# Two-layer trunk with differential attention, gated linear recurrence and gated MLP

A Trainium2 kernel in Tile, and a series of changes to it. Each change is traced through the code, then its result is given.

The kernel streams the four projection weights as 400 units of sixteen 128 by 128 blocks. The `sync` queue loads each unit into one of three `raw` slots, ScalarE rounds it to a float32r high part `hi`, VectorE subtracts to get the low part `lo`, and TensorE multiplies both against activations split the same way. `next_blocks` counts blocks, and `defer` and `steps` place the elementwise work of the recurrence, attention and MLP at fixed block counts between the matmuls. Under `tc.manual_schedule()` each engine receives its instructions in the order written, while semaphores and slot waits are generated from the tiles that each instruction touches. The first four units are interleaved with the loads of `x` in slices of one feature, so `first_groups` can start before the whole input has arrived.

## The inputs

The reference program's inputs, by name, type and shape:

~~~text
x: float32 [1, 256, 2048]
positions: int32 [1, 256]
attn_norm: float32 [2, 2048]
w_in: float32 [2, 2048, 5120]
lambda_q1: float32 [2, 64]
lambda_k1: float32 [2, 64]
lambda_q2: float32 [2, 64]
lambda_k2: float32 [2, 64]
subln: float32 [2, 128]
lru_conv_w: float32 [2, 4, 1024]
lru_conv_b: float32 [2, 1024]
gate_a_w: float32 [2, 8, 128, 128]
gate_a_b: float32 [2, 8, 128]
gate_x_w: float32 [2, 8, 128, 128]
gate_x_b: float32 [2, 8, 128]
lru_lambda: float32 [2, 1024]
lru_norm: float32 [2, 1024]
w_out: float32 [2, 2048, 2048]
mlp_norm: float32 [2, 2048]
w_up: float32 [2, 2048, 12288]
ffn_conv_w: float32 [2, 3, 12288]
ffn_conv_b: float32 [2, 12288]
w_down: float32 [2, 6144, 2048]
final_norm: float32 [2048]
~~~

## The kernel

This version passes the check below.

~~~python
import math
from contextlib import ExitStack
import concourse.bass as bass
import concourse.tile as tile
from concourse import mybir
from concourse._compat import with_exitstack
F32 = mybir.dt.float32
F32R = mybir.dt.float32r
I32 = mybir.dt.int32
AF = mybir.ActivationFunctionType
ALU = mybir.AluOpType
AX = mybir.AxisListType
P = 128
D_MODEL = 2048
SEQ = 256
DEPTH = 2
HEADS = 8
QK_DIM = 64
V_DIM = 128
LRU = 1024
LT = LRU // P
D_FF = 6144
EPS = 1e-6
KD = D_MODEL // P
NPAIR = KD // 2
NPH = D_FF // P // 2
UB = 16
U_IN = 40
U_OUT = 16
U_UP = 96
U_DN = 48
U_LAYER = U_IN + U_OUT + U_UP + U_DN
C_AN, C_MN, C_SUB, C_LCW, C_LCB = 0, 16, 32, 33, 65
C_GB, C_LAM, C_LN, C_FCW, C_FCB = 73, 89, 97, 105, 393
C_LAYER = 489
C_FN = DEPTH * C_LAYER
C_ALL = C_FN + 16
K_ID, K_MASK, K_INVF, K_SIGN, K_ALL = 0, 128, 256, 257, 258
LAM_INIT = [0.8 - 0.6 * math.exp(-0.3 * l) for l in range(DEPTH)]
TWO_PI = 2.0 * math.pi
C1 = 6.28125
C2 = 0.001934051513671875
C3 = TWO_PI - C1 - C2
MAGIC = 12582912.0
PI_LO = 3.1415925
SB = 8
FIRST = 4
FIRST_LEAD = 4
HI_LEAD = 3
LO_LEAD = 2
RAW_BUFS = 3
HI_BUFS = 5
LO_BUFS = 4
@with_exitstack
def trunk_kernel(ctx: ExitStack, tc: tile.TileContext, w, x, gains, pos, cst, kc, lamv, gw, out):
    nc = tc.nc
    pe, act, dve, pool, sync = nc.tensor, nc.scalar, nc.vector, nc.gpsimd, nc.sync
    const = ctx.enter_context(tc.tile_pool(name="const", bufs=1))
    rawp = ctx.enter_context(tc.tile_pool(name="raw", bufs=RAW_BUFS))
    hip = ctx.enter_context(tc.tile_pool(name="hi", bufs=HI_BUFS))
    lop = ctx.enter_context(tc.tile_pool(name="lo", bufs=LO_BUFS))
    xhp = ctx.enter_context(tc.tile_pool(name="xh", bufs=KD))
    actp = ctx.enter_context(tc.tile_pool(name="actp", bufs=24))
    t2 = ctx.enter_context(tc.tile_pool(name="t2", bufs=7))
    t1 = ctx.enter_context(tc.tile_pool(name="t1", bufs=8))
    rp = ctx.enter_context(tc.tile_pool(name="rp", bufs=1))
    sm = ctx.enter_context(tc.tile_pool(name="sm", bufs=16))
    ps_main = ctx.enter_context(tc.tile_pool(name="ps_main", bufs=3, space=bass.MemoryType.PSUM))
    ps_sc = ctx.enter_context(tc.tile_pool(name="ps_sc", bufs=1, space=bass.MemoryType.PSUM))
    ps_t = ctx.enter_context(tc.tile_pool(name="ps_t", bufs=3, space=bass.MemoryType.PSUM))
    def tmp2(name):
        return t2.tile([P, 2, SEQ + 2], F32, tag="t2", name=name)[:, :, 0:SEQ]
    def tmp1(name, n=SEQ):
        return t1.tile([P, SEQ + 3], F32, tag="t1", name=name)[:, 0:n]
    def small(name, n):
        return sm.tile([P, 16], F32, tag="sm", name=name)[:, 0:n]
    gain_sb = const.tile([P, 2 * KD], F32, name="gain_sb")
    cst_sb = const.tile([P, C_ALL], F32, name="cst_sb")
    kc_sb = const.tile([P, K_ALL], F32, name="kc_sb")
    lam_sb = t2.tile([P, 2, SEQ + 2], F32, tag="t2", name="lam_sb").rearrange("p a b -> p (a b)")[
        :, 0:DEPTH * 4 * QK_DIM
    ]
    pos_sb = t1.tile([P, SEQ], I32, tag="ti1", name="pos_sb", bufs=1)
    gw_sb = const.tile([P, 2 * LT, P], F32, name="gw_sb")
    x_sb = [const.tile([P, 2, SEQ], F32, name=f"x{i}") for i in range(NPAIR)]
    cos_sb = const.tile([P, SEQ], F32, name="cos_sb")
    sin_sb = const.tile([P, SEQ], F32, name="sin_sb")
    ones = const.tile([P, 1], F32, name="ones")
    mones = const.tile([P, 1], F32, name="mones")
    mhalf = const.tile([P, 2], F32, name="mhalf")
    hb_sb = const.tile([P, DEPTH, 2 * LT], F32, name="hb_sb")
    sp2_sb = const.tile([P, DEPTH, LT], F32, name="sp2_sb")
    gsub_sb = const.tile([P, DEPTH], F32, name="gsub_sb")
    nlam_sb = const.tile([P, DEPTH], F32, name="nlam_sb")
    ident = kc_sb[:, K_ID:K_ID + P]
    def ccol(l, c, n=1):
        return cst_sb[:, l * C_LAYER + c:l * C_LAYER + c + n]
    raw_t, hi_t, lo_t = {}, {}, {}
    n_units = DEPTH * U_LAYER
    state = {"load": 0, "hi": 0, "lo": 0, "blk": 0, "seq": 0, "ready": 0}
    def load_to(u):
        while state["load"] <= min(u, n_units - 1):
            v = state["load"]
            raw_t[v] = rawp.tile([P, UB * P], F32, tag="raw", name=f"raw{v}")
            sync.dma_start(out=raw_t[v], in_=w[v])
            state["load"] += 1
    n_split = n_units * UB // SB
    def raw_part(v):
        ru, part = divmod(v, UB // SB)
        return raw_t[ru][:, part * SB * P:(part + 1) * SB * P]
    def hi_to(u):
        while state["hi"] <= min(u, n_split - 1):
            v = state["hi"]
            hi_t[v] = hip.tile([P, SB * P], F32R, tag="hi", name=f"hi{v}")
            act.activation(out=hi_t[v], in_=raw_part(v), func=AF.Copy)
            state["hi"] += 1
    def lo_to(u):
        while state["lo"] <= min(u, n_split - 1):
            v = state["lo"]
            lo_t[v] = lop.tile([P, SB * P], F32R, tag="lo", name=f"lo{v}")
            dve.tensor_tensor(out=lo_t[v], in0=raw_part(v), in1=hi_t[v].bitcast(F32), op=ALU.subtract)
            if (v + 1) % (UB // SB) == 0:
                raw_t.pop(v // (UB // SB))
            state["lo"] += 1
    deferred = []
    def defer(n, fn):
        state["seq"] += 1
        deferred.append((state["blk"] + n, state["seq"], fn))
    def steps(*pairs):
        for n, fn in pairs:
            defer(n, fn)
    def run_due(everything=False):
        while True:
            due = [d for d in deferred if everything or d[0] <= state["blk"]]
            if not due:
                return
            d = min(due, key=lambda e: e[0])
            deferred.remove(d)
            d[2]()
    def next_blocks(n):
        b = state["blk"]
        u, s = divmod(b, SB)
        if s == 0:
            hi_t.pop(u - 1, None)
            lo_t.pop(u - 1, None)
            lo_to(u)
            if state["ready"] * SB >= FIRST * KD:
                hi_to(u + HI_LEAD)
        elif s == SB // 2:
            lo_to(u + LO_LEAD)
            load_to(min(state["lo"], state["ready"]) // (UB // SB) + RAW_BUFS - 1)
        run_due()
        state["blk"] += n
        return hi_t[u][:, s * P:(s + n) * P], lo_t[u][:, s * P:(s + n) * P]
    def group(dst, table, keys, wide=True):
        last = len(keys) - 1
        for i, key in enumerate(keys):
            wh, wl = next_blocks(1)
            block(dst, wh, wl, table[key], i == 0, i == last, wide)
    def block(dst, wh, wl, o, first, last, wide):
        if wide:
            pe.matmul(out=dst, lhsT=wh, rhs=o.rearrange("p a b -> p (a b)"), start=first, stop=False)
        else:
            pe.matmul(out=dst, lhsT=wh, rhs=o[:, 0], start=first, stop=False)
            pe.matmul(out=dst, lhsT=wh, rhs=o[:, 1], start=False, stop=False)
        pe.matmul(out=dst[:, 0:SEQ], lhsT=wl, rhs=o[:, 0], start=False, stop=last)
    def evacuate(pb, dst):
        def second_half():
            act.activation(out=dst, in_=pb[:, SEQ:], func=AF.Copy)
        def first_half():
            dve.tensor_tensor(out=dst, in0=pb[:, 0:SEQ], in1=dst, op=ALU.add)
        steps((1, second_half), (3, first_half))
    def bank(name):
        return ps_main.tile([P, 512], F32, tag="main", name=name)
    def tbank(name, n=512):
        return ps_t.tile([P, 512], F32, tag="t", name=name)[:, 0:n]
    xh = {}
    def split_high(pool_, tag, name, src, scale):
        t = pool_.tile([P, 2, SEQ], F32R, tag=tag, name=name)
        act.activation(out=t[:, 0], in_=src, func=AF.Copy, scale=scale)
        return t
    def split_low(t, src, scale):
        dve.scalar_tensor_tensor(
            out=t[:, 1], in0=src, scalar=scale, in1=t[:, 0].bitcast(F32), op0=ALU.mult, op1=ALU.subtract
        )
    class Sums:
        def __init__(self, name, width):
            self.name, self.width, self.n = name, width, 0
        def add(self, sq):
            if self.n == 0:
                self.acc = rp.tile([P, 2, SEQ], F32, tag="acc", name=f"acc_{self.name}", bufs=1)
                pool.tensor_copy(out=self.acc, in_=sq)
            else:
                pool.tensor_tensor(out=self.acc, in0=self.acc, in1=sq, op=ALU.add)
            self.n += 1
        def fold(self):
            pool.tensor_tensor(out=self.acc[:, 0], in0=self.acc[:, 0], in1=self.acc[:, 1], op=ALU.add)
        def total(self):
            ps = tbank(f"ss_{self.name}", 2)
            for tb in range(2):
                pe.matmul(
                    out=ps[:, tb:tb + 1], lhsT=self.acc[:, 0, tb * P:(tb + 1) * P], rhs=ones, start=True, stop=True
                )
            self.column([ps[:, 0:1], ps[:, 1:2]])
        def column(self, sums):
            v = small(f"v_{self.name}", 2)
            for tb in range(2):
                dve.tensor_scalar(
                    out=v[:, tb:tb + 1], in0=sums[tb], scalar1=1.0 / self.width, scalar2=EPS, op0=ALU.mult, op1=ALU.add
                )
            self.col = rp.tile([P, 2], F32, tag=f"col_{self.name[0]}", name=f"col_{self.name}", bufs=2)
            pool.tensor_tensor(out=self.col, in0=v, in1=mhalf, op=ALU.pow)
        def spread(self):
            pb = tbank(f"rb_{self.name}", SEQ)
            for tb in range(2):
                pe.matmul(
                    out=pb[:, tb * P:(tb + 1) * P], lhsT=self.col[:, tb:tb + 1].to_broadcast([P, P]), rhs=ident,
                    start=True, stop=True,
                )
            return pb
        def to_row(self):
            pb = self.spread()
            self.row = rp.tile([P, SEQ], F32, tag=f"row_{self.name[0]}", name=f"row_{self.name}", bufs=1)
            act.activation(out=self.row, in_=pb, func=AF.Copy)
        def finish(self, start):
            steps((start, self.fold), (start + 5, self.total), (start + 14, self.to_row))
        def row2(self):
            return self.row.unsqueeze(1).to_broadcast([P, 2, SEQ])
    def setup_tables():
        work, rest = tmp2("turns"), tmp2("rest")
        ang, n = work[:, 0], work[:, 1]
        part = {0.0: rest[:, 0], 0.25: rest[:, 1]}
        def angle():
            dve.tensor_copy(out=n, in_=pos_sb)
            dve.tensor_scalar(out=ang, in0=n, scalar1=kc_sb[:, K_INVF:K_INVF + 1], scalar2=None, op0=ALU.mult)
        def turns(quarter):
            dve.tensor_scalar(out=n, in0=ang, scalar1=1.0 / TWO_PI, scalar2=quarter, op0=ALU.mult, op1=ALU.add)
            dve.tensor_scalar(out=n, in0=n, scalar1=MAGIC, scalar2=None, op0=ALU.add)
            dve.tensor_scalar(out=n, in0=n, scalar1=MAGIC, scalar2=None, op0=ALU.subtract)
        def reduced(quarter):
            f = part[quarter]
            dve.scalar_tensor_tensor(out=f, in0=n, scalar=-C1, in1=ang, op0=ALU.mult, op1=ALU.add)
            dve.scalar_tensor_tensor(out=f, in0=n, scalar=-C2, in1=f, op0=ALU.mult, op1=ALU.add)
            dve.scalar_tensor_tensor(out=f, in0=n, scalar=-C3, in1=f, op0=ALU.mult, op1=ALU.add)
        def bounded(quarter):
            f = part[quarter]
            dve.tensor_scalar(out=f, in0=f, scalar1=quarter * TWO_PI, scalar2=PI_LO, op0=ALU.add, op1=ALU.min)
            dve.tensor_scalar(out=f, in0=f, scalar1=-PI_LO, scalar2=None, op0=ALU.max)
        def sines():
            act.activation(out=sin_sb, in_=rest[:, 0], func=AF.Sin)
            act.activation(out=cos_sb, in_=rest[:, 1], func=AF.Sin)
        def signed():
            dve.tensor_scalar(
                out=sin_sb, in0=sin_sb, scalar1=kc_sb[:, K_SIGN:K_SIGN + 1], scalar2=None, op0=ALU.mult
            )
        steps(
            (0, angle), (18, lambda: turns(0.0)), (36, lambda: reduced(0.0)), (54, lambda: bounded(0.0)),
            (72, lambda: turns(0.25)), (90, lambda: reduced(0.25)), (108, lambda: bounded(0.25)), (120, sines),
            (130, signed),
        )
    def setup_decay():
        def both(c, n):
            return cst_sb[:, 0:DEPTH * C_LAYER].rearrange("p (l c) -> p l c", l=DEPTH)[:, :, c:c + n]
        def vec(name):
            return small(name, DEPTH * LT).rearrange("p (l c) -> p l c", l=DEPTH)
        lam = both(C_LAM, LT)
        e, z, z2, q = (vec(name) for name in ("e", "z", "z2", "q"))
        s = small("s", 2 * DEPTH)
        def exps():
            act.activation(out=e, in_=lam, func=AF.Abs)
            act.activation(out=e, in_=e, func=AF.Exp, scale=-1.0)
            pairs = lam_sb.rearrange("p (m t b) -> p m t b", t=2, b=QK_DIM)
            pr = tmp2("pr")[:, 0].rearrange("p (m b) -> p m b", b=QK_DIM)
            dve.tensor_tensor(out=pr, in0=pairs[:, :, 0], in1=pairs[:, :, 1], op=ALU.mult)
            dve.reduce_sum(out=s, in_=pr, axis=AX.X)
            act.activation(out=s, in_=s, func=AF.Exp)
        def argument():
            dve.tensor_scalar(out=z, in0=e, scalar1=2.0, scalar2=None, op0=ALU.add)
            dve.reciprocal(out=z, in_=z)
            dve.tensor_mul(out=z, in0=z, in1=e)
            dve.tensor_mul(out=z2, in0=z, in1=z)
            dve.tensor_scalar(out=q, in0=z2, scalar1=1.0 / 19.0, scalar2=None, op0=ALU.mult)
            for l in range(DEPTH):
                d = s[:, 2 * l:2 * l + 1]
                dve.tensor_tensor(out=d, in0=s[:, 2 * l + 1:2 * l + 2], in1=d, op=ALU.subtract)
                dve.tensor_scalar(
                    out=nlam_sb[:, l:l + 1], in0=d, scalar1=LAM_INIT[l], scalar2=None, op0=ALU.subtract
                )
        def terms(a, b):
            for i in range(a, b, -1):
                dve.scalar_tensor_tensor(
                    out=q, in0=q, scalar=1.0 / (2 * i + 1), in1=z2, op0=ALU.add, op1=ALU.mult
                )
        def close():
            dve.scalar_tensor_tensor(out=q, in0=q, scalar=1.0, in1=z, op0=ALU.add, op1=ALU.mult)
            dve.tensor_scalar(out=e, in0=lam, scalar1=-2.0, scalar2=0.0, op0=ALU.mult, op1=ALU.max)
            dve.scalar_tensor_tensor(out=sp2_sb, in0=q, scalar=4.0, in1=e, op0=ALU.mult, op1=ALU.add)
            dve.tensor_scalar(out=hb_sb, in0=both(C_GB, 2 * LT), scalar1=0.5, scalar2=None, op0=ALU.mult)
            for l in range(DEPTH):
                dve.tensor_scalar(
                    out=gsub_sb[:, l:l + 1], in0=ccol(l, C_SUB), scalar1=1.0 - LAM_INIT[l], scalar2=None,
                    op0=ALU.mult,
                )
        steps((0, exps), (6, argument), (12, lambda: terms(8, 4)), (16, lambda: terms(4, 0)), (20, close))
    mixed = {}
    pair = {}
    def lru_front(l, j, wait=None):
        xs = t1.tile([P, SEQ + 3], F32, tag="t1", name=f"xs{l}_{j}")
        pool.memset(xs[:, 0:3], 0.0)
        gs = tmp1(f"gs{l}_{j}")
        def scaled(sources):
            row = norms["n"].row
            dve.tensor_tensor(out=xs[:, 3:], in0=sources[0], in1=row, op=ALU.mult)
            dve.tensor_tensor(out=gs, in0=sources[1], in1=row, op=ALU.mult)
        cw = ccol(l, C_LCW + 4 * j, 4)
        if j % 2 == 0:
            for name in ("gl", "th", "bx"):
                pair[name] = actp.tile([P, 2, SEQ], F32, tag="a", name=f"{name}{l}_{j}")
        gl, th, bx = pair["gl"], pair["th"], pair["bx"]
        evacuations = xs[:, 3:], gs
        tr = th[:, j % 2]
        tl = {}
        def first_tap():
            xc = tl["xc"] = tmp1(f"xc{l}_{j}")
            act.activation(out=xc, in_=xs[:, 0:SEQ], func=AF.Identity, scale=cw[:, 0:1], bias=ccol(l, C_LCB + j))
            act.activation(out=gl[:, j % 2], in_=gs, func=AF.Gelu_apprx_tanh)
        def taps():
            xc = tl["xc"]
            for i in range(1, 4):
                dve.scalar_tensor_tensor(
                    out=xc, in0=xs[:, i:i + SEQ], scalar=cw[:, i:i + 1], in1=xc, op0=ALU.mult, op1=ALU.add
                )
        def gates():
            gp = tl["gp"] = tbank(f"gp{l}_{j}")
            for i in range(2):
                pe.matmul(
                    out=gp[:, i * SEQ:(i + 1) * SEQ], lhsT=gw_sb[:, i * LT + j], rhs=tl["xc"], start=True, stop=True
                )
        def tanhs():
            sp, gp = sp2_sb[:, l, j:j + 1], tl["gp"]
            ti = tl["ti"] = tmp1(f"ti{l}_{j}")
            act.activation(out=tr, in_=gp[:, 0:SEQ], func=AF.Tanh, scale=0.5, bias=hb_sb[:, l, j:j + 1])
            act.activation(
                out=ti, in_=gp[:, SEQ:], func=AF.Tanh, scale=0.5, bias=hb_sb[:, l, LT + j:LT + j + 1]
            )
            act.activation(out=tr, in_=tr, func=AF.Tanh, scale=sp, bias=sp)
        def gated():
            dve.scalar_tensor_tensor(out=bx[:, j % 2], in0=tl["ti"], scalar=1.0, in1=tl["xc"], op0=ALU.add, op1=ALU.mult)
            if j % 2:
                lru_back(l, j - 1, gl, th, bx)
        def start(pb=None):
            if pb is None:
                n, sources = wait, evacuations
            else:
                n, sources = 0, (pb[:, 0:SEQ], pb[:, SEQ:])
            steps(
                (n, lambda: scaled(sources)), (n + 2, first_tap), (n + 5, taps), (n + 24, gates), (n + 27, tanhs),
                (n + 31, gated),
            )
        return start if wait is None else (evacuations, start)
    def lru_back(l, j0, gl, th, bx):
        sq = tmp2(f"sq{l}_{j0}")
        u = tmp2(f"u{l}_{j0}")
        y = bx
        def root():
            act.activation(out=sq, in_=th, func=AF.Sqrt)
        def denominator():
            act.activation(out=u, in_=th, func=AF.Identity, bias=ones)
        def invert(i):
            dve.reciprocal(out=u[:, i], in_=u[:, i])
        def decay():
            act.activation(out=th, in_=u, func=AF.Identity, scale=2.0, bias=mones)
            dve.tensor_tensor(out=sq, in0=sq, in1=u, op=ALU.mult)
        def force():
            dve.tensor_tensor(out=bx, in0=sq, in1=bx, op=ALU.mult)
        def scans():
            for i in range(2):
                dve.tensor_tensor_scan(
                    out=u[:, i], data0=th[:, i], data1=bx[:, i], initial=0.0, op0=ALU.mult, op1=ALU.add
                )
        def gate():
            dve.tensor_tensor(out=y, in0=u, in1=gl, op=ALU.mult)
            pool.tensor_tensor(out=gl, in0=y, in1=y, op=ALU.mult)
            lru_sums[l].add(gl)
            lru_y[j0] = y
            if j0 == LT - 2:
                lru_sums[l].finish(18)
                for p in range(0, LT, 2):
                    lru_split(l, p, 36 + 5 * p)
        steps(
            (1, denominator), (3, lambda: invert(0)), (8, root), (10, lambda: invert(1)), (15, decay), (20, force), (24, scans),
            (28, gate),
        )
    lru_y = {}
    def lru_split(l, j0, start):
        parts = {}
        def scaled():
            y = lru_y[j0]
            dve.tensor_tensor(out=y, in0=y, in1=lru_sums[l].row2(), op=ALU.mult)
        def high():
            for i in range(2):
                parts[i] = split_high(actp, "a", f"ml{l}_{j0 + i}", lru_y[j0][:, i], ccol(l, C_LN + j0 + i))
        def low():
            y = lru_y.pop(j0)
            for i in range(2):
                split_low(parts[i], y[:, i], ccol(l, C_LN + j0 + i))
                mixed[HEADS + j0 + i] = parts[i]
        steps((start, scaled), (start + 3, high), (start + 7, low))
    lru_sums = {}
    SEG = ((0, P), (P, 3 * P))
    vals = {}
    def attention(l, h, tabs):
        qk = tmp2(f"qk{l}_{h}")
        rot = tmp2(f"rot{l}_{h}")
        cr, sr = (t.unsqueeze(1).to_broadcast([P, 2, SEQ]) for t in tabs)
        mx = small(f"mx{l}_{h}", 4).rearrange("p (q c) -> p q c", q=2)
        tot = small(f"tot{l}_{h}", 4).rearrange("p (q c) -> p q c", q=2)
        ss = small(f"oss{l}_{h}", 2)
        rs = small(f"ors{l}_{h}", 2)
        tl = {}
        quarters = [slice(qb * P, (qb + 1) * P) for qb in range(2)]
        def turns(pb):
            both = pb.rearrange("p (a b) -> p a b", a=2)
            dve.stream_shuffle(rot, both, [(i + 16) % 32 for i in range(32)])
            dve.tensor_tensor(out=qk, in0=both, in1=cr, op=ALU.mult)
        def rope():
            dve.tensor_tensor(out=rot, in0=rot, in1=sr, op=ALU.mult)
            dve.tensor_tensor(out=qk, in0=qk, in1=rot, op=ALU.add)
        def scores():
            s = tl["s"] = ps_sc.tile([P, 2, 512], F32, tag="sc", name=f"s{l}_{h}")
            for qb, (a, b) in enumerate(SEG):
                for c in range(2):
                    r = slice(c * QK_DIM, (c + 1) * QK_DIM)
                    pe.matmul(
                        out=s[:, c, a:b], lhsT=qk[r, 0, quarters[qb]], rhs=qk[r, 1, 0:(qb + 1) * P],
                        start=True, stop=True,
                    )
        def maxima():
            s = tl["s"]
            diag = s.rearrange("p c (b t) -> p c b t", b=2)[:, :, :, 0:P]
            mask = kc_sb[:, K_MASK:K_MASK + P].unsqueeze(1).unsqueeze(1).to_broadcast([P, 2, 2, P])
            dve.tensor_tensor(out=diag, in0=diag, in1=mask, op=ALU.add)
            for qb, (a, b) in enumerate(SEG):
                dve.reduce_max(out=mx[:, qb], in_=s[:, :, a:b], axis=AX.X)
            dve.tensor_scalar(out=mx, in0=mx, scalar1=-scale, scalar2=None, op0=ALU.mult)
        scale = QK_DIM ** -0.5
        def exps():
            s = tl["s"]
            tl["p"] = [
                actp.tile([P, 4 * P], F32, tag="a", name=f"pr{l}_{h}_{c}")[:, 0:3 * P] for c in range(2)
            ]
            for qb, (a, b) in enumerate(SEG):
                for c in range(2):
                    act.activation(
                        out=tl["p"][c][:, a:b], in_=s[:, c, a:b], func=AF.Exp, scale=scale, bias=mx[:, qb, c:c + 1],
                        accum_out=tot[:, qb, c:c + 1],
                    )
        def weights():
            dve.reciprocal(out=tot, in_=tot)
            dve.tensor_scalar(
                out=tot[:, :, 1], in0=tot[:, :, 1], scalar1=nlam_sb[:, l:l + 1], scalar2=None, op0=ALU.mult
            )
        def second():
            p1 = tl["p"][1]
            for qb, (a, b) in enumerate(SEG):
                act.activation(out=p1[:, a:b], in_=p1[:, a:b], func=AF.Copy, scale=tot[:, qb, 1:2])
        def difference():
            p0, p1 = tl["p"]
            for qb, (a, b) in enumerate(SEG):
                dve.scalar_tensor_tensor(
                    out=p0[:, a:b], in0=p0[:, a:b], scalar=tot[:, qb, 0:1], in1=p1[:, a:b],
                    op0=ALU.mult, op1=ALU.add,
                )
        def turn():
            tb = tl["tb"] = tbank(f"at{l}_{h}", 3 * P)
            for i in range(3):
                pe.transpose(out=tb[:, i * P:(i + 1) * P], in_=tl["p"][0][:, i * P:(i + 1) * P], identity=ident)
            tl.pop("p")
        def turned():
            tl["at"] = t2.tile([P, 4 * P + 4], F32, tag="t2", name=f"at_sb{l}_{h}")[:, 0:3 * P]
            act.activation(out=tl["at"], in_=tl["tb"], func=AF.Copy)
        def values():
            at, ob = tl["at"], tbank(f"ob{l}_{h}", 2 * P)
            g, c = divmod(h, 4)
            v = [vals[g, tb][:, c * P:(c + 1) * P] for tb in range(2)]
            pe.matmul(out=ob[:, 0:P], lhsT=at[:, 0:P], rhs=v[0], start=True, stop=True)
            pe.matmul(out=ob[:, P:], lhsT=at[:, P:2 * P], rhs=v[0], start=True, stop=False)
            pe.matmul(out=ob[:, P:], lhsT=at[:, 2 * P:], rhs=v[1], start=False, stop=True)
            tl["ob"] = ob
        def squares():
            o = tl["o"] = tmp1(f"o{l}_{h}")
            for qb, r in enumerate(quarters):
                act.activation(out=o[:, r], in_=tl["ob"][:, r], func=AF.Square, accum_out=ss[:, qb:qb + 1])
        def mean():
            dve.tensor_scalar(out=ss, in0=ss, scalar1=1.0 / V_DIM, scalar2=EPS, op0=ALU.mult, op1=ALU.add)
            pool.tensor_tensor(out=rs, in0=ss, in1=mhalf, op=ALU.pow)
        def normed():
            for qb, r in enumerate(quarters):
                act.activation(out=tl["o"][:, r], in_=tl["ob"][:, r], func=AF.Copy, scale=rs[:, qb:qb + 1])
        def back():
            tb = tl["tb"] = tbank(f"ot{l}_{h}", SEQ)
            for qb, r in enumerate(quarters):
                pe.transpose(out=tb[:, r], in_=tl["o"][:, r], identity=ident)
        def high():
            tl["m"] = split_high(actp, "a", f"ma{l}_{h}", tl["tb"], gsub_sb[:, l:l + 1])
        def low():
            split_low(tl["m"], tl["tb"], gsub_sb[:, l:l + 1])
            mixed[h] = tl["m"]
        def start(pb):
            steps(
                (1, lambda: turns(pb)), (5, rope), (16, scores), (19, maxima), (26, exps), (32, weights),
                (36, second), (39, difference), (51, turn), (54, turned), (62, values), (65, squares), (69, mean),
                (75, normed), (83, back), (86, high), (90, low),
            )
        return start
    hidden = {}
    def mlp_front(l, i):
        us = t2.tile([P, 2, SEQ + 2], F32, tag="t2", name=f"us{l}_{i}")
        pool.memset(us[:, :, 0:2], 0.0)
        def scaled(source):
            dve.tensor_tensor(out=us[:, :, 2:], in0=source, in1=norms["m"].row2(), op=ALU.mult)
        cc = tmp2(f"cc{l}_{i}")
        tiles = (i, 2 * NPH + i)
        t = actp.tile([P, 2, SEQ], F32R, tag="a", name=f"h{l}_{i}")
        def first_tap():
            for s, t in enumerate(tiles):
                act.activation(
                    out=cc[:, s], in_=us[:, s, 0:SEQ], func=AF.Identity, scale=ccol(l, C_FCW + 3 * t),
                    bias=ccol(l, C_FCB + t),
                )
        def taps(s):
            for j in range(1, 3):
                dve.scalar_tensor_tensor(
                    out=cc[:, s], in0=us[:, s, j:j + SEQ], scalar=ccol(l, C_FCW + 3 * tiles[s] + j), in1=cc[:, s],
                    op0=ALU.mult, op1=ALU.add,
                )
        def gelu():
            act.activation(out=cc[:, 0], in_=cc[:, 0], func=AF.Gelu_apprx_tanh)
        def close():
            dve.tensor_tensor(out=cc[:, 0], in0=cc[:, 0], in1=cc[:, 1], op=ALU.mult)
        def high():
            act.activation(out=t[:, 0], in_=cc[:, 0], func=AF.Copy)
        def low():
            dve.tensor_tensor(out=t[:, 1], in0=cc[:, 0], in1=t[:, 0].bitcast(F32), op=ALU.subtract)
            hidden[i] = t
        def start(pb=None):
            n, source = (5, us[:, :, 2:]) if pb is None else (0, pb.rearrange("p (a b) -> p a b", a=2))
            steps(
                (n, lambda: scaled(source)), (n + 2, first_tap), (n + 4, lambda: taps(0)), (n + 6, lambda: taps(1)),
                (n + 7, gelu), (n + 10, close), (n + 12, high), (n + 14, low),
            )
        return (us[:, 0, 2:], us[:, 1, 2:]), start
    def next_operand(k, gain, tag):
        xk = x_sb[k // 2][:, k % 2]
        xh[k] = split_high(xhp, "xh", f"xh{tag}_{k}", xk, gain)
        split_low(xh[k], xk, gain)
    def square_pair(i, sums):
        sq = tmp2(f"xq_{sums.name}_{i}")
        act.activation(out=sq, in_=x_sb[i], func=AF.Square)
        sums.add(sq)
    norms = {}
    features = range(KD)
    def narrow_pair(name, start):
        pb = bank(name)
        for s in range(2):
            group(pb[:, s * SEQ:(s + 1) * SEQ], xh, features, wide=False)
        start(pb)
    def wide_pair(name, made):
        evacuations, start = made
        for s in range(2):
            pb = bank(f"{name}_{s}")
            group(pb, xh, features)
            evacuate(pb, evacuations[s])
        start()
    def later_inputs():
        sync.dma_start(out=gw_sb, in_=gw[0])
        sync.dma_start(out=pos_sb, in_=pos[0].partition_broadcast(P))
    def first_groups():
        fronts = [lru_front(0, j, wait) for j, wait in ((0, 16), (1, 20))]
        sc = ps_sc.tile([P, 2, 512], F32, tag="sc", name="rb0_0")
        pb = [sc[:, 0], sc[:, 1], bank("rb0_1_0"), bank("rb0_1_1")]
        for i in range(NPAIR):
            defer(20 + 4 * i, lambda i=i: square_pair(i, norms["n"]))
        norms["n"].finish(62)
        defer(51, setup_decay)
        state["hi"] = state["lo"] = FIRST * KD // SB
        defer(38, later_inputs)
        for k in range(KD + FIRST_LEAD):
            if k < KD:
                v, part = divmod(k * FIRST, SB)
                cols = slice(part * P, (part + FIRST) * P)
                if part == 0:
                    hi_t[v] = hip.tile([P, SB * P], F32R, tag="hi", name=f"hi{v}")
                    lo_t[v] = lop.tile([P, SB * P], F32R, tag="lo", name=f"lo{v}")
                raw = raw_part(v)[:, cols]
                next_operand(k, gain_sb[:, k:k + 1], "s")
                act.activation(out=hi_t[v][:, cols], in_=raw, func=AF.Copy)
                dve.tensor_tensor(out=lo_t[v][:, cols], in0=raw, in1=hi_t[v][:, cols].bitcast(F32), op=ALU.subtract)
                del raw
                state["ready"] = (k + 1) * FIRST // SB
                if (k + 1) * FIRST % UB == 0:
                    raw_t.pop(k * FIRST // UB)
            if k >= FIRST_LEAD:
                i = k - FIRST_LEAD
                for s in range(FIRST):
                    wh, wl = next_blocks(1)
                    block(pb[s], wh, wl, xh[i], i == 0, i == KD - 1, True)
        state["ready"] = n_split
        for j, (evacuations, start) in enumerate(fronts):
            for s in range(2):
                evacuate(pb[2 * j + s], evacuations[s])
            start()
    def add_group(pb, k):
        xk = x_sb[k // 2][:, k % 2]
        for s in range(2):
            dve.tensor_tensor(out=xk, in0=pb[:, s * SEQ:(s + 1) * SEQ], in1=xk, op=ALU.add)
    def final_gain(k):
        xk = x_sb[k // 2][:, k % 2]
        act.activation(out=xk, in_=xk, func=AF.Copy, scale=cst_sb[:, C_FN + k:C_FN + k + 1])
    def closing_norm(pb):
        n = norms["n"]
        ss = [tbank(f"ss_last_{tb}", 1) for tb in range(2)]
        sq = tmp2("sq_last")
        def add_square(s):
            act.activation(out=sq[:, s], in_=x_sb[-1][:, s], func=AF.Square)
        def add_sums(src, start=False, stop=False):
            for tb in range(2):
                pe.matmul(out=ss[tb], lhsT=src[:, tb * P:(tb + 1) * P], rhs=ones, start=start, stop=stop)
        add_square(0)
        final_gain(KD - 2)
        steps(
            (2, n.fold), (12, lambda: add_sums(n.acc[:, 0], start=True)), (14, lambda: add_sums(sq[:, 0])),
        )
        group(pb[:, 0:SEQ], hidden, range(NPH, 2 * NPH), wide=False)
        dve.tensor_tensor(out=x_sb[-1][:, 1], in0=pb[:, 0:SEQ], in1=x_sb[-1][:, 1], op=ALU.add)
        add_square(1)
        add_sums(sq[:, 1], stop=True)
        final_gain(KD - 1)
        n.column(ss)
        rows = n.spread().unsqueeze(1).to_broadcast([P, 2, SEQ])
        for i in range(NPAIR):
            dve.tensor_tensor(out=x_sb[i], in0=x_sb[i], in1=rows, op=ALU.mult)
            (sync if i % 2 else nc.scalar).dma_start(out=out[:, 2 * i:2 * i + 2], in_=x_sb[i])
    with tc.manual_schedule():
        nc.scalar.dma_start(out=gain_sb, in_=gains)
        for u in range(FIRST):
            raw_t[u] = rawp.tile([P, UB * P], F32, tag="raw", name=f"raw{u}")
        state["load"] = FIRST
        for k in features:
            u, part = divmod(k * FIRST, UB)
            cols = slice(part * P, (part + FIRST) * P)
            if k < 2:
                sync.dma_start(out=x_sb[0][:, k], in_=x[:, k])
            elif k % 2 == 0:
                sync.dma_start(out=x_sb[k // 2], in_=x[:, k:k + 2])
            sync.dma_start(out=raw_t[u][:, cols], in_=w[u, :, cols])
        load_to(FIRST)
        sync.dma_start(out=kc_sb, in_=kc)
        sync.dma_start(out=cst_sb, in_=cst)
        sync.dma_start(out=lam_sb, in_=lamv[0].partition_broadcast(P))
        dve.memset(ones, 1.0)
        dve.memset(mones, -1.0)
        dve.memset(mhalf, -0.5)
        norms["n"] = Sums("n_first", D_MODEL)
        table = small("table", 1)
        act.activation(out=table, in_=ones, func=AF.Gelu_apprx_tanh)
        for l in range(DEPTH):
            last = l == DEPTH - 1
            if l:
                sync.dma_start(out=gw_sb, in_=gw[l])
            lru_sums[l] = Sums(f"l{l}", LRU)
            for j in range(LT):
                if l == 0 and j < 2:
                    if j == 0:
                        first_groups()
                    continue
                narrow_pair(f"rb{l}_{j}", lru_front(l, j))
                if l == 0 and j == 3:
                    setup_tables()
            norm = norms["n"]
            tabs = [rp.tile([P, SEQ], F32, tag=nm, name=f"{nm}{l}", bufs=1) for nm in ("cr", "sr")]
            def turn_tables(tabs=tabs, norm=norm):
                for tab, t in zip(tabs, (cos_sb, sin_sb)):
                    pool.tensor_tensor(out=tab, in0=t, in1=norm.row, op=ALU.mult)
            defer(70, turn_tables)
            for g in range(2):
                pv = [bank(f"pv{l}_{g}_{tb}") for tb in range(2)]
                for k in features:
                    wh, wl = next_blocks(4)
                    for tb in range(2):
                        th_, tl_ = (xh[k][:, s, tb * P:(tb + 1) * P] for s in range(2))
                        pe.matmul(out=pv[tb], lhsT=th_, rhs=wh, start=(k == 0), stop=False)
                        pe.matmul(out=pv[tb], lhsT=th_, rhs=wl, start=False, stop=False)
                        pe.matmul(out=pv[tb], lhsT=tl_, rhs=wh, start=False, stop=(k == KD - 1))
                for tb in range(2):
                    v = actp.tile([P, 512], F32, tag="a", name=f"v{l}_{g}_{tb}")
                    act.activation(out=v, in_=pv[tb], func=AF.Copy, scale=norm.col[:, tb:tb + 1])
                    vals[g, tb] = v
            for h in range(HEADS):
                narrow_pair(f"qk{l}_{h}", attention(l, h, tabs))
            mn = norms["m"] = Sums(f"m{l}", D_MODEL)
            for k in features:
                pb = bank(f"po{l}_0_{k}")
                group(pb, mixed, range(HEADS, HEADS + LT))
                add_group(pb, k)
            for i in range(NPAIR):
                pb = bank(f"po{l}_1_{i}")
                for s in range(2):
                    group(pb[:, s * SEQ:(s + 1) * SEQ], mixed, range(HEADS), wide=False)
                dve.tensor_tensor(
                    out=x_sb[i], in0=pb.rearrange("p (a b) -> p a b", a=2), in1=x_sb[i], op=ALU.add
                )
                for k in (2 * i, 2 * i + 1):
                    next_operand(k, ccol(l, C_MN + k), f"m{l}")
                square_pair(i, mn)
            mixed.clear()
            mn.finish(13)
            for half in range(2):
                for i in range(half * NPH, (half + 1) * NPH):
                    made = mlp_front(l, i)
                    if i % NPH == NPH - 1:
                        narrow_pair(f"pu{l}_{i}", made[1])
                    else:
                        wide_pair(f"pu{l}_{i}", made)
                if half:
                    norms["n"] = Sums("n_last" if last else f"n{l}", D_MODEL)
                for k in features:
                    closing = last and half and k == KD - 1
                    pb = bank(f"pd{l}_{half}_{k}")
                    if closing:
                        break
                    group(pb, hidden, range(half * NPH, (half + 1) * NPH))
                    add_group(pb, k)
                    if not half:
                        continue
                    if last:
                        if k % 2:
                            square_pair(k // 2, norms["n"])
                            for q in (k - 1, k):
                                final_gain(q)
                    else:
                        next_operand(k, ccol(l + 1, C_AN + k), f"n{l}")
                        if k % 2:
                            square_pair(k // 2, norms["n"])
                if not (last and half):
                    hidden.clear()
            if not last:
                norms["n"].finish(13)
        closing_norm(pb)
def _feature_order():
    rows = []
    for c in range(2):
        for quad in range(2):
            for half in range(2):
                rows += [c * QK_DIM + half * 32 + quad * 16 + i for i in range(16)]
    return rows
def _weight_stream(np, w_in, w_out, w_up, w_down):
    units = np.empty((DEPTH * U_LAYER, P, UB, P), np.float32)
    order = np.array(_feature_order())
    for l in range(DEPTH):
        b = l * U_LAYER
        wi = w_in[l].reshape(KD, P, U_IN, P)
        for j in range(LT):
            xg = np.stack([wi[:, :, 24 + j], wi[:, :, 32 + j]])
            units[b + 2 * j:b + 2 * j + 2] = xg.reshape(2, UB, P, P).transpose(0, 2, 1, 3)
        if l == 0:
            first = units[0:FIRST].reshape(FIRST, P, KD, P).transpose(2, 0, 1, 3)
            units[0:FIRST] = first.reshape(FIRST, UB, P, P).transpose(0, 2, 1, 3)
        wv = w_in[l][:, 2048:3072].reshape(4, 4, P, 2, 4, P).transpose(3, 0, 2, 1, 4, 5)
        units[b + 16:b + 24] = wv.reshape(8, P, UB, P)
        for h in range(HEADS):
            units[b + 24 + 2 * h] = wi[:, :, h][:, :, order].transpose(1, 0, 2)
            units[b + 25 + 2 * h] = wi[:, :, HEADS + h][:, :, order].transpose(1, 0, 2)
        b += U_IN
        for half, rows in enumerate((slice(1024, 2048), slice(0, 1024))):
            wo = w_out[l][rows].reshape(8, P, 8, 2, P).transpose(2, 1, 3, 0, 4)
            units[b + 8 * half:b + 8 * half + 8] = wo.reshape(8, P, UB, P)
        b += U_OUT
        wu = w_up[l].reshape(KD, P, 2, 2 * NPH, P)
        wd = w_down[l].reshape(2, NPH, P, KD, P)
        for half in range(2):
            part = wu[:, :, :, half * NPH:(half + 1) * NPH].transpose(3, 2, 1, 0, 4)
            units[b:b + 2 * NPH] = part.reshape(2 * NPH, P, UB, P)
            b += 2 * NPH
            dn = wd[half].transpose(2, 0, 1, 3).reshape(24, UB, P, P).transpose(0, 2, 1, 3)
            units[b:b + 24] = dn
            b += 24
    return units.reshape(DEPTH * U_LAYER, P, UB * P)
def _columns(np, a):
    a = np.asarray(a)
    return np.ascontiguousarray(a.reshape(-1, P).T)
def kernel(
    x, positions, attn_norm, w_in, lambda_q1, lambda_k1, lambda_q2, lambda_k2, subln, lru_conv_w, lru_conv_b,
    gate_a_w, gate_a_b, gate_x_w, gate_x_b, lru_lambda, lru_norm, w_out, mlp_norm, w_up, ffn_conv_w, ffn_conv_b,
    w_down, final_norm,
):
    import numpy as np
    import concourse.bacc as bacc
    from concourse.bass_utils import run_bass_kernel_spmd
    f = lambda a: np.asarray(a)
    packed = []
    for l in range(DEPTH):
        packed += [
            _columns(np, f(attn_norm)[l]),
            _columns(np, f(mlp_norm)[l]),
            _columns(np, f(subln)[l]),
            f(lru_conv_w)[l].reshape(4, LT, P).transpose(2, 1, 0).reshape(P, 4 * LT),
            _columns(np, f(lru_conv_b)[l]),
            _columns(np, f(gate_a_b)[l]),
            _columns(np, f(gate_x_b)[l]),
            _columns(np, f(lru_lambda)[l]),
            _columns(np, f(lru_norm)[l]),
            f(ffn_conv_w)[l].reshape(3, 96, P).transpose(2, 1, 0).reshape(P, 288),
            _columns(np, f(ffn_conv_b)[l]),
        ]
    packed.append(_columns(np, final_norm))
    rows = np.array(_feature_order())
    freq = (np.float32(1.0) / (np.float32(10000.0) ** (np.arange(0, QK_DIM, 2, dtype=np.float32) / np.float32(QK_DIM)))).astype(np.float32)
    shape_consts = np.zeros((P, K_ALL), np.float32)
    shape_consts[:, K_ID:K_ID + P] = np.eye(P, dtype=np.float32)
    shape_consts[:, K_MASK:K_MASK + P] = np.where(np.arange(P)[:, None] >= np.arange(P)[None, :], 0.0, -1e30)
    shape_consts[:, K_INVF] = freq[rows % 32]
    shape_consts[:, K_SIGN] = np.where(rows % QK_DIM < 32, -1.0, 1.0)
    gates = np.stack([f(gate_a_w), f(gate_x_w)], axis=1).reshape(DEPTH, 2 * LT, P, P).transpose(0, 2, 1, 3)
    lams = np.stack([f(lambda_q1), f(lambda_k1), f(lambda_q2), f(lambda_k2)], axis=1).reshape(1, -1)
    arrays = {
        "in_w": _weight_stream(np, f(w_in), f(w_out), f(w_up), f(w_down)),
        "in_x": f(x)[0].T.reshape(KD, P, SEQ).transpose(1, 0, 2),
        "in_gains": _columns(np, f(attn_norm)),
        "in_pos": f(positions),
        "in_cst": np.concatenate(packed, axis=1),
        "in_kc": shape_consts,
        "in_lamv": lams,
        "in_gw": gates,
    }
    arrays = {n: np.ascontiguousarray(a) for n, a in arrays.items()}
    nc = bacc.Bacc("TRN2", target_bir_lowering=False, num_devices=1)
    args = [
        nc.dram_tensor(n, a.shape, mybir.dt.from_np(a.dtype), kind="ExternalInput").ap() for n, a in arrays.items()
    ]
    args.append(nc.dram_tensor("out_0", (P, KD, SEQ), F32, kind="ExternalOutput").ap())
    with tile.TileContext(nc) as tc:
        trunk_kernel(tc, *args)
    r = run_bass_kernel_spmd(nc, [arrays], core_ids=[0])
    got = np.asarray(r.results[0]["out_0"])
    return np.ascontiguousarray(got.transpose(1, 0, 2).reshape(D_MODEL, SEQ).T)[None]
~~~

## The check

Each version is built for the chip and then run in the instruction-level simulator with its race detector on. The run must end, and the outputs must be finite and agree with the reference within bounds. A version can fail by a data race (a PSUM bank conflict among them), a semaphore race, a deadlock, NaN or inf, wrong values, a read of memory that it has not written, or a refusal by the build. The simulator fills memory that was never written with NaN and refuses most reads of bytes that still belong to an earlier tile. Tile gives a tile its slot at its first write; tiles of one tag take their slots in the order in which the code first writes them, while other ready work may be reordered; a deadlock over slots is found when the kernel is built.

## Change 1, to the kernel above

~~~diff
--- before.py
+++ after.py
@@ -45,7 +45,7 @@
 PI_LO = 3.1415925
 SB = 8
 FIRST = 4
-FIRST_LEAD = 4
+FIRST_LEAD = 3
 HI_LEAD = 3
 LO_LEAD = 2
 RAW_BUFS = 3
@@ -699,20 +699,19 @@
             for h in range(HEADS):
                 narrow_pair(f"qk{l}_{h}", attention(l, h, tabs))
             mn = norms["m"] = Sums(f"m{l}", D_MODEL)
-            for k in features:
-                pb = bank(f"po{l}_0_{k}")
-                group(pb, mixed, range(HEADS, HEADS + LT))
-                add_group(pb, k)
-            for i in range(NPAIR):
-                pb = bank(f"po{l}_1_{i}")
-                for s in range(2):
-                    group(pb[:, s * SEQ:(s + 1) * SEQ], mixed, range(HEADS), wide=False)
-                dve.tensor_tensor(
-                    out=x_sb[i], in0=pb.rearrange("p (a b) -> p a b", a=2), in1=x_sb[i], op=ALU.add
-                )
-                for k in (2 * i, 2 * i + 1):
-                    next_operand(k, ccol(l, C_MN + k), f"m{l}")
-                square_pair(i, mn)
+            for half in range(2):
+                keys = range(HEADS) if half else range(HEADS, HEADS + LT)
+                for i in range(NPAIR):
+                    pb = bank(f"po{l}_{half}_{i}")
+                    for s in range(2):
+                        group(pb[:, s * SEQ:(s + 1) * SEQ], mixed, keys, wide=False)
+                    dve.tensor_tensor(
+                        out=x_sb[i], in0=pb.rearrange("p (a b) -> p a b", a=2), in1=x_sb[i], op=ALU.add
+                    )
+                    if half:
+                        for k in (2 * i, 2 * i + 1):
+                            next_operand(k, ccol(l, C_MN + k), f"m{l}")
+                        square_pair(i, mn)
             mixed.clear()
             mn.finish(13)
             for half in range(2):
~~~

The change lowers `FIRST_LEAD` from 4 to 3 and makes the recurrent half of the output projection accumulate feature pairs in one narrow bank, as the attention half does. Two things are to be checked: whether every `hi_t` and `lo_t` block that `next_blocks` returns in `first_groups` is written by then, and whether the second group's `start=True` in each `po` bank leaves the first group's finished sums intact.

Blocks 4i to 4i + 3 belong to feature i. Trip k = i writes those columns of `hi_t[i // 2]` and `lo_t[i // 2]`, and with `FIRST_LEAD = 3` they are returned in trip i + 3. In trip 13 (block 40) `ready` is 7, and 7 * 8 < 64 holds `hi_to(8)` back. `hi7` is first written in trip 14 and `hi8` in trip 15, from `raw4`. The first `square_pair`, at block 20, falls in trip 8. Its `t2` tile follows `lam_sb`, queued on `sync` behind `raw3` and `raw4`, which need only the reads of `raw0` and `raw1` in trips 0 to 7.

Each `po` bank takes 24 matmuls into columns 0 to 255, then 24 into 256 to 511. The Trainium skill's page "PSUM — Partial Sum Buffer" says that a group's first matmul clears the bank's has_written bits, not its data, and that matmuls complete in program order. The first half is finished and never written again, so its sums stand until VectorE adds the bank to `x_sb[i]`. `wo` is packed as pair, `s`, key, the order of the new loop.

Verdict: it passes the check.

Result: the version passed the check.

## Change 2, to the kernel above

~~~diff
--- before.py
+++ after.py
@@ -801,21 +801,25 @@
     packed = []
     for l in range(DEPTH):
         packed += [
-            _columns(np, f(attn_norm)[l]),
-            _columns(np, f(mlp_norm)[l]),
-            _columns(np, f(subln)[l]),
             f(lru_conv_w)[l].reshape(4, LT, P).transpose(2, 1, 0).reshape(P, 4 * LT),
             _columns(np, f(lru_conv_b)[l]),
             _columns(np, f(gate_a_b)[l]),
             _columns(np, f(gate_x_b)[l]),
             _columns(np, f(lru_lambda)[l]),
             _columns(np, f(lru_norm)[l]),
+        ]
+    for l in range(DEPTH):
+        packed += [
+            _columns(np, f(attn_norm)[l]),
+            _columns(np, f(mlp_norm)[l]),
+            _columns(np, f(subln)[l]),
             f(ffn_conv_w)[l].reshape(3, 96, P).transpose(2, 1, 0).reshape(P, 288),
             _columns(np, f(ffn_conv_b)[l]),
         ]
     packed.append(_columns(np, final_norm))
     rows = np.array(_feature_order())
-    freq = (np.float32(1.0) / (np.float32(10000.0) ** (np.arange(0, QK_DIM, 2, dtype=np.float32) / np.float32(QK_DIM)))).astype(np.float32)
+    powers = np.power(10000.0, np.arange(0, QK_DIM, 2) / QK_DIM).astype(np.float32)
+    freq = np.float32(1.0) / powers
     shape_consts = np.zeros((P, K_ALL), np.float32)
     shape_consts[:, K_ID:K_ID + P] = np.eye(P, dtype=np.float32)
     shape_consts[:, K_MASK:K_MASK + P] = np.where(np.arange(P)[:, None] >= np.arange(P)[None, :], 0.0, -1e30)
~~~

The change packs the recurrent-branch constants of both layers ahead of the remaining constants of both layers, and computes the rotary powers in float64 before rounding to float32. Two things are to be checked: whether every column that `ccol`, `both` and `C_FN` address in `cst_sb` holds the constant its offset names, and whether the new `freq` stays close enough to the reference frequencies at every position.

`ccol` still reads column `l * C_LAYER + c` with `C_LAYER = 489`, and `both` still cuts `cst_sb` into 489-column layers. The new packing lays down 32 + 8 + 8 + 8 + 8 + 8 = 72 recurrent columns for each layer, then 16 + 16 + 1 + 288 + 96 = 417 for each layer. The total is 144 + 834 + 16 = 994, which is `C_ALL`, so the array keeps its shape, and the final norm still starts at 978, which is `C_FN`.

The other layer offsets miss, except `C_FCW` and `C_FCB` of layer 1, whose columns 594 and 882 are unchanged. `C_LCW = 33` lands in `lru_conv_b` of layer 0, which now fills columns 32 to 39, so in layer 0 `first_tap` and `taps` of j = 0 multiply by biases. `C_MN = 16` lands in `lru_conv_w`, so layer 0's MLP operands are scaled by convolution taps. `C_LAM = 89` lands in layer 1's `lru_conv_w`, which fills 72 to 103.

The new `freq` rounds a float64 power to float32, a shift of a few last-place units, near 1e-7 relative. An angle of 1000 radians moves by about 1e-4, which is harmless. The misplaced constants make the output wrong.

Verdict: it gives wrong values.

Result: the version gave wrong values.

~~~text
output 0 (1, 256, 2048): relative error 1.396e+00 (under 2e-2 is asked for); farthest at (0, 145, 1624): -27.093021392822266 for 26.544992446899414
~~~

## Change 3, on top of change 1

~~~diff
--- before.py
+++ after.py
@@ -45,7 +45,7 @@
 PI_LO = 3.1415925
 SB = 8
 FIRST = 4
-FIRST_LEAD = 3
+FIRST_LEAD = 4
 HI_LEAD = 3
 LO_LEAD = 2
 RAW_BUFS = 3
@@ -144,8 +144,7 @@
             hi_t.pop(u - 1, None)
             lo_t.pop(u - 1, None)
             lo_to(u)
-            if state["ready"] * SB >= FIRST * KD:
-                hi_to(u + HI_LEAD)
+            hi_to(u + HI_LEAD)
         elif s == SB // 2:
             lo_to(u + LO_LEAD)
             load_to(min(state["lo"], state["ready"]) // (UB // SB) + RAW_BUFS - 1)
@@ -582,7 +581,7 @@
         for i in range(NPAIR):
             defer(20 + 4 * i, lambda i=i: square_pair(i, norms["n"]))
         norms["n"].finish(62)
-        defer(51, setup_decay)
+        defer(50, setup_decay)
         state["hi"] = state["lo"] = FIRST * KD // SB
         defer(38, later_inputs)
         for k in range(KD + FIRST_LEAD):
@@ -641,6 +640,14 @@
         for i in range(NPAIR):
             dve.tensor_tensor(out=x_sb[i], in0=x_sb[i], in1=rows, op=ALU.mult)
             (sync if i % 2 else nc.scalar).dma_start(out=out[:, 2 * i:2 * i + 2], in_=x_sb[i])
+    def wake_clock():
+        zeros = tmp2("zeros")
+        dve.memset(zeros, 0.0)
+        woken = tbank("woken")
+        for _ in range(2):
+            pe.matmul(out=woken, lhsT=zeros[:, 0, 0:P], rhs=zeros, start=True, stop=True)
+        seen = small("seen", 1)
+        defer(8, lambda: dve.tensor_copy(out=seen, in_=woken[:, 0:1]))
     with tc.manual_schedule():
         nc.scalar.dma_start(out=gain_sb, in_=gains)
         for u in range(FIRST):
@@ -664,6 +671,7 @@
         norms["n"] = Sums("n_first", D_MODEL)
         table = small("table", 1)
         act.activation(out=table, in_=ones, func=AF.Gelu_apprx_tanh)
+        wake_clock()
         for l in range(DEPTH):
             last = l == DEPTH - 1
             if l:
~~~

The change restores `FIRST_LEAD` to 4, calls `hi_to` without its `ready` guard, starts `setup_decay` a block earlier, and adds and calls `wake_clock`. Two things are to be checked: whether `hi8` is first written after `hi7` and only when `raw4` and a `hi` slot can become available, and whether `zeros` and `woken` are written before their reads and release their slots without blocking later tiles.

`state["hi"]` starts at 64 // 8 = 8, so the unguarded `hi_to(u + HI_LEAD)` does nothing until u = 5. That is block 40, in trip k = 14 with `FIRST_LEAD = 4`, after the same trip has first written `hi7` (56 / 8). `hi8` reads `raw4`, which takes the slot of `raw1`, last read in trip 7. Its own slot among five is the one `hi3` leaves after block 31. This place holds.

`zeros` is set by `dve.memset(zeros, 0.0)` before two matmuls read it, and `woken` is copied at block 8. But `zeros` comes from `tmp2`, tag `t2`, and the first `t2` tile the code writes is `lam_sb`. The memset therefore waits for the `lam_sb` DMA, which is queued on `sync` after the DMAs into `raw3`. With `RAW_BUFS = 3`, `raw3` waits for `raw0`.

`raw0` is released only after VectorE has made `lo0` and `lo1` from it, four subtractions in trips 0 to 3, all written after `wake_clock()`. VectorE is stopped at the memset, so `raw0` stays held, `raw3` and `lam_sb` never start, and the memset never gets its slot.

Verdict: it deadlocks.

Result: the version deadlocked.

~~~text
DeadlockException: Deadlock detected!
Tile raw3_123 (needed by I-144, InstDMACopy from kernel.py::663) is waiting for a slot of tag 'raw' of pool 'raw' (bufs=3); all of that tag's slots are held by raw0_120, raw1_121, raw2_122.
If the tiles on a line above must be live at the same time, raise bufs= for their tag or give some of them another tag.
  line 849, in kernel: with tile.TileContext(nc) as tc:
~~~

## Change 4, to the kernel above

This one passes the check and is taken as given; a later change starts from it.

~~~diff
--- before.py
+++ after.py
@@ -641,6 +641,14 @@
         for i in range(NPAIR):
             dve.tensor_tensor(out=x_sb[i], in0=x_sb[i], in1=rows, op=ALU.mult)
             (sync if i % 2 else nc.scalar).dma_start(out=out[:, 2 * i:2 * i + 2], in_=x_sb[i])
+    def wake_clock():
+        zeros = tmp2("zeros")
+        dve.memset(zeros, 0.0)
+        woken = tbank("woken")
+        for _ in range(2):
+            pe.matmul(out=woken, lhsT=zeros[:, 0, 0:P], rhs=zeros, start=True, stop=True)
+        seen = small("seen", 1)
+        defer(8, lambda: dve.tensor_copy(out=seen, in_=woken[:, 0:1]))
     with tc.manual_schedule():
         nc.scalar.dma_start(out=gain_sb, in_=gains)
         for u in range(FIRST):
~~~

## Change 5, to the kernel above

~~~diff
--- before.py
+++ after.py
@@ -223,32 +223,33 @@
             self.row = rp.tile([P, SEQ], F32, tag=f"row_{self.name[0]}", name=f"row_{self.name}", bufs=1)
             act.activation(out=self.row, in_=pb, func=AF.Copy)
         def finish(self, start):
-            steps((start, self.fold), (start + 5, self.total), (start + 14, self.to_row))
+            steps((start, self.fold), (start + 5, self.total), (start + 12, self.to_row))
         def row2(self):
             return self.row.unsqueeze(1).to_broadcast([P, 2, SEQ])
     def setup_tables():
-        work, rest = tmp2("turns"), tmp2("rest")
-        ang, n = work[:, 0], work[:, 1]
-        part = {0.0: rest[:, 0], 0.25: rest[:, 1]}
+        pf, ang = tmp1("pf"), tmp1("ang")
+        rest = {}
         def angle():
-            dve.tensor_copy(out=n, in_=pos_sb)
-            dve.tensor_scalar(out=ang, in0=n, scalar1=kc_sb[:, K_INVF:K_INVF + 1], scalar2=None, op0=ALU.mult)
+            dve.tensor_copy(out=pf, in_=pos_sb)
+            dve.tensor_scalar(out=ang, in0=pf, scalar1=kc_sb[:, K_INVF:K_INVF + 1], scalar2=None, op0=ALU.mult)
         def turns(quarter):
+            n = rest[quarter, "n"] = tmp1("turns")
             dve.tensor_scalar(out=n, in0=ang, scalar1=1.0 / TWO_PI, scalar2=quarter, op0=ALU.mult, op1=ALU.add)
             dve.tensor_scalar(out=n, in0=n, scalar1=MAGIC, scalar2=None, op0=ALU.add)
             dve.tensor_scalar(out=n, in0=n, scalar1=MAGIC, scalar2=None, op0=ALU.subtract)
         def reduced(quarter):
-            f = part[quarter]
+            n = rest.pop((quarter, "n"))
+            f = rest[quarter] = tmp1("rest")
             dve.scalar_tensor_tensor(out=f, in0=n, scalar=-C1, in1=ang, op0=ALU.mult, op1=ALU.add)
             dve.scalar_tensor_tensor(out=f, in0=n, scalar=-C2, in1=f, op0=ALU.mult, op1=ALU.add)
             dve.scalar_tensor_tensor(out=f, in0=n, scalar=-C3, in1=f, op0=ALU.mult, op1=ALU.add)
         def bounded(quarter):
-            f = part[quarter]
+            f = rest[quarter]
             dve.tensor_scalar(out=f, in0=f, scalar1=quarter * TWO_PI, scalar2=PI_LO, op0=ALU.add, op1=ALU.min)
             dve.tensor_scalar(out=f, in0=f, scalar1=-PI_LO, scalar2=None, op0=ALU.max)
         def sines():
-            act.activation(out=sin_sb, in_=rest[:, 0], func=AF.Sin)
-            act.activation(out=cos_sb, in_=rest[:, 1], func=AF.Sin)
+            act.activation(out=sin_sb, in_=rest.pop(0.0), func=AF.Sin)
+            act.activation(out=cos_sb, in_=rest.pop(0.25), func=AF.Sin)
         def signed():
             dve.tensor_scalar(
                 out=sin_sb, in0=sin_sb, scalar1=kc_sb[:, K_SIGN:K_SIGN + 1], scalar2=None, op0=ALU.mult
~~~

The change moves the scratch of `setup_tables` from two `t2` tiles to `t1` tiles created step by step, and runs `to_row` two blocks earlier. Two things are to be checked: whether the eight `t1` slots hold `ang`, `turns` and `rest` alongside the `lru_front` tiles without a circular wait, and whether each earlier `to_row` still follows its `col` write and the last read of the previous `row`.

`setup_tables` is called at block 128, after `gated` of j = 2 at 96 + 31 = 127. From there `lru_front` holds at most four `t1` tiles, two blocks into a window: `xs`, `gs` and `xc` of one j and the next `xs`. `xs` and `gs` are last read by block 5 of the window, before `ti` is written at 27. The tables also hold at most four: `pf` ends in `angle`, and block 218 has `ang`, the second `turns` and both `rest`. Four and four fit eight slots, and every release depends only on instructions written earlier, so no circle closes.

`total` calls `column`, which writes `col`; `to_row` follows seven blocks later, and the dependency on `col` holds its matmul. The row is written at 62 + 12 = 74, before `scaled` at 80. For `n0` and `m` it comes at 25, before 32 and 37, and for `l` at 30, before `lru_split` at 36. Each one-slot `row` tag was last read a layer earlier: `turn_tables` of layer 0 runs at block 326, and the next `row_n` is written at 3225.

Verdict: it passes the check.

Result: the version passed the check.

## Change 6, on top of change 4

~~~diff
--- before.py
+++ after.py
@@ -582,7 +582,7 @@
         for i in range(NPAIR):
             defer(20 + 4 * i, lambda i=i: square_pair(i, norms["n"]))
         norms["n"].finish(62)
-        defer(51, setup_decay)
+        defer(50, setup_decay)
         state["hi"] = state["lo"] = FIRST * KD // SB
         defer(38, later_inputs)
         for k in range(KD + FIRST_LEAD):
@@ -672,6 +672,7 @@
         norms["n"] = Sums("n_first", D_MODEL)
         table = small("table", 1)
         act.activation(out=table, in_=ones, func=AF.Gelu_apprx_tanh)
+        wake_clock()
         for l in range(DEPTH):
             last = l == DEPTH - 1
             if l:
~~~

The change calls the already defined `wake_clock` after the early Gelu activation and starts `setup_decay` at block 50 instead of 51. Two things are to be checked: whether `zeros`, `woken` and `seen` are written before any read and return their slots without a circular wait, and whether `setup_decay` at block 50 finds its inputs loaded and a `t2` slot for `pr` while `lam_sb` is still held.

`wake_clock` in the version it starts from takes `zeros` from `tmp2`, clears it with `dve.memset(zeros, 0.0)`, runs two matmuls into `woken` and copies one column to `seen` at block 8. Each write precedes its read. The tag of `zeros` is `t2`, and `lam_sb` is the `t2` tile written just before it in the code, by `sync`. So the memset cannot be given a slot until the `lam_sb` DMA has one.

That DMA follows the loads of `raw3` on `sync`. `raw0`, `raw1` and `raw2` fill the three `raw` slots, so `raw3` needs `raw0` back. `raw0` is read in trips 0 to 3 of `first_groups` by four ScalarE copies and four VectorE subtractions, and VectorE has the memset queued ahead of all four. Memset, `lam_sb`, `raw3`, `raw0`, subtraction, memset: the circle is closed.

At block 50 `exps` needs `cst_sb`, `lam_sb` and a slot for `pr`. The last square takes its `t2` tile at block 48, and six slots rotate beside `lam_sb`, so that place is sound. The circle closes before block 50.

Verdict: it deadlocks.

Result: the version deadlocked.

~~~text
DeadlockException: Deadlock detected!
Tile raw3_123 (needed by I-144, InstDMACopy from kernel.py::664) is waiting for a slot of tag 'raw' of pool 'raw' (bufs=3); all of that tag's slots are held by raw0_120, raw1_121, raw2_122.
If the tiles on a line above must be live at the same time, raise bufs= for their tag or give some of them another tag.
  line 851, in kernel: with tile.TileContext(nc) as tc:
~~~
